# A change to a kernel

A Trainium2 kernel in Tile. Each change is traced through the code before it is run; then its result is given, and at the end why.

## The inputs

From the reference program:

~~~python
D_MODEL = 1024
BATCH = 1
SEQ = 512
DEPTH = 2
A_HEADS = 8
A_HEAD_DIM = 64
A_WIDTH = A_HEADS * A_HEAD_DIM
A_DECAY_LORA = 64
A_ICLR_LORA = 64
A_VRES_LORA = 32
A_GATE_LORA = 128
A_GN_EPS = 64e-5
B_HEADS = 8
B_NOPE_DIM = 64
B_ROPE_DIM = 32
B_V_DIM = 64
B_Q_RANK = 384
B_KV_RANK = 256
B_WIDTH = B_HEADS * B_V_DIM
ROPE_THETA = 10000.0
Q_BLOCK = 128
C_HEADS = 4
C_EXPAND = 128
C_HEAD_DIM = 128
C_FDIM = C_HEADS * C_EXPAND
C_WIDTH = C_HEADS * C_HEAD_DIM
C_CHUNK = 64
C_MIN_FORGET = 1e-6
D_FF = 2816
N_BRANCH = 3
MACARON_WEIGHT = 0.5
NORM_EPS = 1e-6
A_SPLITS = (A_WIDTH, A_WIDTH, A_WIDTH, A_DECAY_LORA, A_ICLR_LORA, A_GATE_LORA)
REST_SPLITS = (B_Q_RANK, B_KV_RANK, B_ROPE_DIM, C_FDIM, C_FDIM, C_WIDTH, C_WIDTH, N_BRANCH * D_MODEL)
A_COLS = sum(A_SPLITS)
N_IN = A_COLS + sum(REST_SPLITS)
kernel_name = 'hybrid_rwkv7_mla_hgrn2_macaron'
~~~

The reference program's inputs, by name, type and shape:

~~~text
x: float32 [1, 512, 1024]
positions: int32 [1, 512]
ffn1_pre_g: float32 [2, 1024]
ffn1_post_g: float32 [2, 1024]
ffn1_w_gate: float32 [2, 1024, 2816]
ffn1_w_up: float32 [2, 1024, 2816]
ffn1_w_down: float32 [2, 2816, 1024]
mix_pre_g: float32 [2, 1024]
mix_post_g: float32 [2, 1024]
w_in: float32 [2, 1024, 7584]
rwkv_mu: float32 [2, 1792]
rwkv_w0: float32 [2, 512]
rwkv_w_up: float32 [2, 64, 512]
rwkv_a0: float32 [2, 512]
rwkv_a_up: float32 [2, 64, 512]
rwkv_g_up: float32 [2, 128, 512]
rwkv_k_k: float32 [2, 512]
rwkv_k_a: float32 [2, 512]
rwkv_r_k: float32 [2, 8, 64]
rwkv_gn_g: float32 [2, 512]
rwkv_gn_b: float32 [2, 512]
rwkv_vres_down: float32 [1, 1024, 32]
rwkv_vres_mu: float32 [1, 32]
rwkv_vres_up: float32 [1, 32, 512]
rwkv_v0: float32 [1, 512]
rwkv_out: float32 [2, 512, 1024]
mla_q_norm_g: float32 [2, 384]
mla_w_uq: float32 [2, 384, 768]
mla_kv_norm_g: float32 [2, 256]
mla_w_ukv: float32 [2, 256, 1024]
mla_out: float32 [2, 512, 1024]
hgrn_lower_bounds: float32 [2, 512]
hgrn_norm_g: float32 [2, 128]
hgrn_out: float32 [2, 512, 1024]
w_o: float32 [2, 1024, 1024]
ffn2_pre_g: float32 [2, 1024]
ffn2_post_g: float32 [2, 1024]
ffn2_w_gate: float32 [2, 1024, 2816]
ffn2_w_up: float32 [2, 1024, 2816]
ffn2_w_down: float32 [2, 2816, 1024]
~~~

## The kernel

This version passes the check below. Parts that the changes do not touch are left out, as marked.

~~~python
from contextlib import ExitStack, contextmanager
import math
from functools import partial
from itertools import chain
import numpy as np
import concourse.bass as bass
import concourse.tile as tile
from concourse import mybir
from concourse._compat import with_exitstack
F32 = mybir.dt.float32
F32R = mybir.dt.float32r
I32 = mybir.dt.int32
AF = mybir.ActivationFunctionType
ALU = mybir.AluOpType
AX = mybir.AxisListType
PSUM = bass.MemoryType.PSUM
DRAM = bass.MemoryType.DRAM
P = 128
D = 1024
T = 512
L = 2
NT = T // P
KD = D // P
FF = 2816
NF = FF // P
EPS = 1e-6
CH = 64
NC = T // CH
GN_EPS = 64e-5
KS = 2.0 ** 10
DECAY = math.exp(-0.5)
VEC = {}
# ... lines 33 to 40 left out
NVEC = _r + 5
CONST = {}
# ... lines 43 to 48 left out
NCONST = _c
BANKS = {"pj": (0, 1), "a": (2, 3, 4), "z": (5,), "n": (6,), "y": (7,), "all": tuple(range(8)),
         "t0": (0, 1), "t1": (2, 3), "t2": (4, 5), "t3": (6, 7)}
PLAIN = 2
PUMP = {
# ... lines 54 to 57 left out
def make_consts():
    c = np.zeros((P, NCONST), np.float32)
    def put(name, a):
        s, n = CONST[name]
        c[:a.shape[0], s:s + n] = a
# ... lines 63 to 65 left out
    put("ident", np.eye(P))
    put("tri", np.where(t < 64, s % 64 < t, s % 64 <= t % 64))
    put("ones64", same64)
    put("ones", np.ones((P, P)))
    put("ident64", (s % 64) == (np.arange(64)[None, :]))
    put("scan", np.broadcast_to((np.arange(256) % 64 != 0), (P, 256)))
    put("base", ((s // 8) == (t // 8)) & (s <= t))
    for h in (16, 8):
# ... lines 74 to 79 left out
    put("freq", np.tile(inv, 8)[:, None])
    put("sign", np.where((i % 64 >= 32) & (i % 64 < 48), -1.0, 1.0)[:, None])
    return c
class Core:
    def __init__(self, ctx, tc, args, consts):
# ... lines 85 to 87 left out
        self.sb = ctx.enter_context(tc.tile_pool(name="sb", bufs=1))
        self.dram = ctx.enter_context(tc.tile_pool(name="scratch", bufs=1, space=DRAM))
        self.banks = ctx.enter_context(tc.tile_pool(name="ps", bufs=1, space=PSUM))
# ... lines 91 to 93 left out
        self.tile([P, 96], "pad0")
        self.cst = self.tile([P, -(-NCONST // 128) * 128], "consts")
        self.nc.sync.dma_start(out=self.cst[:, :P], in_=consts[:, :P])
        self.mhalf = self.tile([P, 1], "mhalf")
        self.gn_eps, self.eps = self.tile([P, 1], "gneps"), self.tile([P, 1], "eps")
        for _ in range(4):
            self.tile([P, 2], "ss", bufs=4), self.tile([P, 1], "rs", bufs=4)
        self.tile([P, 40], "pad1")
        self.nc.gpsimd.memset(self.mhalf, -0.5)
    def name(self, base):
        self.n += 1
        return f"{base}_{self.n}"
    def tile(self, shape, tag, dt=F32, bufs=1):
        return self.sb.tile(list(shape), dt, tag=tag, name=self.name(tag), bufs=bufs)
    def t2(self, dt=F32, shape=(P, T)):
        return self.tile(shape, "t", dt, bufs=7)
    def m4(self, shape, dt=F32):
        return self.tile(shape, "m", dt, bufs=4)
    def slot(self, i, shape=(P, 4, T), dt=F32):
        return self.tile(shape, f"s{i}", dt)
    def psum(self, use, shape=(P, 512)):
        banks = BANKS[use]
        i = self.turn.get(use, 0)
        self.turn[use] = i + 1
        tag = f"b{banks[i % len(banks)]}"
        return self.banks.tile(list(shape), F32, tag=tag, name=self.name(tag))
    def c(self, name, rows=P):
        s, n = CONST[name]
        return self.cst[:rows, s:s + n]
    def vec(self, name, l, j=0, n=1):
        r, k = VEC[name]
        return self.vt[:, r + l * k + j:r + l * k + j + n]
    def setup(self):
# ... lines 127 to 141 left out
        self.vt = self.tile([P, P], "vt")
        ps = self.psum("a", (P, P))
        self.transpose(ps, rows)
        nc.vector.tensor_copy(self.vt, ps)
        nc.gpsimd.memset(self.gn_eps, GN_EPS)
        nc.gpsimd.memset(self.eps, EPS)
        self.ones, self.ones64 = self.tile([P, P], "ones", F32R), self.tile([P, P], "ones64", F32R)
        nc.vector.tensor_copy(self.ones, self.c("ones"))
        nc.vector.tensor_copy(self.ones64, self.c("ones64"))
        r, k = VEC["rwkv_mu"]
        self.omu = self.tile([P, L * k + 1], "omu")
        nc.vector.tensor_scalar(self.omu[:, :L * k], self.vt[:, r:r + L * k], -1.0, 1.0, op0=ALU.mult, op1=ALU.add)
        r, k = VEC["rwkv_vres_mu"]
        nc.vector.tensor_scalar(self.omu[:, L * 14:], self.vt[:, r:r + 1], -1.0, 1.0, op0=ALU.mult, op1=ALU.add)
        r, k = VEC["rwkv_k_k"]
        self.k_k = self.tile([P, L * k], "kk")
        nc.vector.tensor_scalar(self.k_k, self.vt[:, r:r + L * k], KS, None, op0=ALU.mult)
        r, k = VEC["rwkv_k_a"]
        self.oka = self.tile([P, L * k], "oka")
        nc.vector.tensor_scalar(self.oka, self.vt[:, r:r + L * k], -1.0, 1.0, op0=ALU.mult, op1=ALU.add)
    def chunk_sums(self, x):
        for i in range(2):
            c = slice(256 * i, 256 * i + 256)
            self.nc.vector.tensor_tensor_scan(x[:, c], self.c("scan"), x[:, c], 0.0, op0=ALU.mult, op1=ALU.add)
    def transpose(self, out, x):
        self.nc.tensor.transpose(out, x, self.c("ident"))
    def split(self, hi, lo, src):
        self.nc.scalar.copy(hi, src)
        self.nc.vector.tensor_sub(lo, src, hi.bitcast(F32))
    def sums(self, ones, x):
        ps, hi, lo = self.psum("a"), self.t2(F32R), self.t2(F32R)
        self.split(hi, lo, x)
        self.nc.tensor.matmul(ps, ones, hi, start=True, stop=False)
        self.nc.tensor.matmul(ps, ones, lo, start=False, stop=True)
        return ps
    def zeros_after(self, x):
        z = self.tile([P, 1], "z0", bufs=2)
        self.nc.vector.tensor_scalar(z, x[:, 0:1], 0.0, None, op0=ALU.mult)
        return z
    def load(self, src, kc, cols, row0=0, col0=0):
        st = self.tile([P, kc, cols], "ws", bufs=2)
        self.nc.sync.dma_start(out=st, in_=src[row0:row0 + kc * P, col0:col0 + cols].rearrange("(k p) c -> p k c", p=P))
        return st
    def wtiles(self, shape):
        return self.tile(shape, "wh", F32R, bufs=3), self.tile(shape, "wl", F32R, bufs=3)
    def part(self, st, slot=None):
        if slot is None:
            hi, lo = self.wtiles(st.shape)
        else:
            both = self.slot(slot, (P, 2, *st.shape[1:]), F32R)
            hi, lo = both[:, 0], both[:, 1]
        self.split(hi, lo, st)
        return hi, lo
    def columns(self, src, kc, cols, col0=0):
        st = self.load(src, kc, cols, col0=col0)
        for s in range(cols // P):
            yield self.part(st[:, :, s * P:(s + 1) * P])
    def mm3(self, out, whi, wlo, xhi, xlo, start, stop, **kw):
        nc = self.nc
        nc.tensor.matmul(out, whi, xhi, start=start, stop=False, **kw)
        nc.tensor.matmul(out, whi, xlo, start=False, stop=False, **kw)
        nc.tensor.matmul(out, wlo, xhi, start=False, stop=stop, **kw)
    def proj(self, ps, w, xhi, xlo, kc=KD):
        wh, wl = w
        for k in range(kc):
            self.mm3(ps, wh[:, k, :], wl[:, k, :], xhi[:, k, :], xlo[:, k, :], k == 0, k == kc - 1)
    def spill(self, ps, dst):
        f = self.tile(ps.shape, "f", bufs=2)
        self.nc.scalar.copy(f, ps)
        self.nc.sync.dma_start(out=dst, in_=f)
    def bcast_gain(self, g):
        t = self.m4((P, D))
        self.nc.sync.dma_start(out=t, in_=g.rearrange("(o d) -> o d", o=1).broadcast_to([P, D]))
        return t
    def rstd(self, halves, w=1.0, beside=lambda i: None):
        nc = self.nc
        ss, r = self.tile([P, 2], "ss", bufs=4), self.tile([P, 1], "rs", bufs=4)
        for i, x in enumerate(halves):
            nc.scalar.activation(self.t2(), x, AF.Square, scale=1.0 / (32.0 * w), accum_out=ss[:, i:i + 1])
            beside(i)
        nc.gpsimd.tensor_scalar(r, ss[:, 0:1], ss[:, 1:2], EPS / (w * w), op0=ALU.add, op1=ALU.add)
        nc.gpsimd.tensor_tensor(r, r, self.mhalf, op=ALU.pow)
        return r
    HALVES = (slice(0, 512), slice(512, 1024))
    def norm(self, h, g, xn):
        r = self.rstd([h[:, c] for c in self.HALVES])
        for c in self.HALVES:
            self.nc.vector.scalar_tensor_tensor(xn[:, c], h[:, c], r, g[:, c], op0=ALU.mult, op1=ALU.mult)
    def spread(self, xn, t, xhi, xlo):
        for half in range(2):
            pt = self.psum(f"t{t}", (P, 4, P))
            for k in range(4):
                kk = half * 4 + k
                self.transpose(pt[:, k, :], xn[:, kk * P:(kk + 1) * P])
            self.split(xhi[:, half * 4:half * 4 + 4, t * P:(t + 1) * P], xlo[:, half * 4:half * 4 + 4, t * P:(t + 1) * P], pt)
    def postnorm(self, h, y, g, w, yg):
        nc = self.nc
        r = self.rstd(y, w, lambda i: nc.vector.tensor_mul(yg[:, self.HALVES[i]], y[i], g[:, self.HALVES[i]]))
        for c in self.HALVES:
            nc.vector.scalar_tensor_tensor(h[:, c], yg[:, c], r, h[:, c], op0=ALU.mult, op1=ALU.add)
class Rwkv:
    def lora_weights(self, l):
        nc = self.nc
        wa = self.t2()
        nc.sync.dma_start(out=wa[0:64, :], in_=self.a["rwkv_w_up"][l])
        nc.sync.dma_start(out=wa[64:128, :], in_=self.a["rwkv_a_up"][l])
        return wa
    def mix(self, dst, ps, mu, omu):
        nc = self.nc
        nc.scalar.activation(dst, ps, AF.Identity, scale=omu)
        nc.vector.scalar_tensor_tensor(dst[:, 1:], ps[:, :T - 1], mu, dst[:, 1:], op0=ALU.mult, op1=ALU.add)
    def rwkv_proj(self, l, xhi, xlo, vres=None):
        nc = self.nc
        S = self.S = {}
        S["lora"], S["gl"] = self.t2(), self.t2()
        S["r"], S["k"], S["v"] = self.slot(0), self.slot(1), self.slot(2)
        rkv = (S["r"], S["k"], S["v"])
        of = lambda f: [partial(f, p, l) for p in range(4)]
        sq, keys, rs, vs = of(self.prep_k), of(self.prep_keys), of(self.prep_r), of(self.prep_v)
        then = {13: (partial(self.prep_lora, l),), 4: sq[0:1], 5: sq[1:2], 6: sq[2:3], 7: (sq[3], partial(self.prep_norms, l)),
# ... lines 262 to 265 left out
        for c in (6, 2, 3, 0, 1, 4, 5):
            for s, w in enumerate(self.columns(self.a["w_in"][l], KD, 256, col0=c * 256)):
                j = 2 * c + s
                ps = self.psum("pj")
# ... lines 270 to 274 left out
                late = then.get(j, ())
                self.pump("A0", j)
        for f in late:
            f()
        nc.sync.dma_start(out=self.yd, in_=S["v"])
    def prep_lora(self, l):
        nc = self.nc
        S = self.S
# ... lines 283 to 290 left out
        for p in range(4):
            for q, dst, bias in ((slice(0, 64), sw, "rwkv_w0"), (slice(64, 128), a, "rwkv_a0")):
                ps = self.psum("a")
                self.mm3(ps, *(y[q, p * P:(p + 1) * P] for y in w), *(y[q] for y in x), True, True)
                nc.scalar.activation(dst[:, p, :], ps, AF.Sigmoid, bias=self.vec(bias, l, p))
        for p in range(4):
            self.chunk_sums(sw[:, p, :])
    def prep_k(self, p, l):
        nc = self.nc
        S = self.S
        if p == 0:
            S["kk"] = self.slot(7)
            S["k_k"] = lambda p: self.k_k[:, 4 * l + p:4 * l + p + 1]
        sq = self.t2()
        nc.scalar.activation(sq, S["k"][:, p, :], AF.Square, scale=S["k_k"](p))
        ps = self.sums(self.ones64, sq)
        nc.vector.tensor_scalar(S["kk"][:, p, :], ps, 1e-24 * KS * KS, None, op0=ALU.max)
    def prep_norms(self, l):
        nc = self.nc
        S = self.S
        kk = S["kk"]
        nc.scalar.activation(kk, kk, AF.Ln)
        nc.scalar.activation(kk, kk, AF.Exp, scale=-0.5)
        self.DL = self.tile([P, 4, NC], "DL")
        S["AR"] = [self.slot(4 + i, (P, 2, 2, T)) for i in range(2)]
        S["BK"] = [self.slot(8 + i, (P, 2, NT, 4, CH)) for i in range(2)]
    def prep_keys(self, p, l):
        nc = self.nc
        S = self.S
        k, sw, a, kk = S["k"], S["sw"], S["a"], S["kk"]
        ch = lambda x: x.rearrange("p (c x) -> p c x", x=CH)
        tu = lambda x: x.rearrange("p (t u x) -> p t u x", u=2, x=CH)
        nc.vector.scalar_tensor_tensor(kk[:, p, :], k[:, p, :], S["k_k"](p), kk[:, p, :], op0=ALU.mult, op1=ALU.mult)
        al, d = S["AR"][p // 2][:, p % 2, 0], S["AR"][p // 2][:, p % 2, 1]
        bk = S["BK"][p // 2][:, p % 2]
        di = self.t2()
        nc.scalar.activation(d, sw[:, p, :], AF.Exp, scale=-DECAY)
        nc.scalar.activation(di, sw[:, p, :], AF.Exp, scale=DECAY)
        nc.vector.tensor_mul(ch(al)[:, :, 1:], ch(kk[:, p])[:, :, 1:], ch(d)[:, :, :CH - 1])
        nc.scalar.copy(ch(al)[:, :, 0:1], ch(kk[:, p])[:, :, 0:1])
        nc.vector.tensor_mul(kk[:, p], kk[:, p], a[:, p])
        nc.vector.tensor_mul(bk[:, :, 0::3, :], tu(kk[:, p]), tu(di))
        nc.scalar.activation(a[:, p, :], a[:, p, :], AF.Identity, scale=self.vec("rwkv_k_a", l, p), bias=self.oka[:, 4 * l + p:4 * l + p + 1])
        nc.vector.tensor_mul(k[:, p, :], k[:, p, :], a[:, p, :])
        nc.vector.tensor_mul(bk[:, :, 1:3, :], tu(k[:, p]), tu(di))
        nc.gpsimd.tensor_copy(self.DL[:, p], ch(d)[:, :, CH - 1])
    def prep_r(self, p, l):
        nc = self.nc
        S = self.S
        r, k, rho = S["r"], S["k"], S["AR"][p // 2][:, p % 2, 1]
        nc.vector.tensor_mul(rho, r[:, p, :], rho)
        nc.vector.scalar_tensor_tensor(r[:, p, :], r[:, p, :], self.vec("rwkv_r_k", l, p), k[:, p, :], op0=ALU.mult, op1=ALU.mult)
    def prep_v(self, p, l):
        nc = self.nc
        S = self.S
        r, v, vres = S["r"], S["v"], S["vres"]
        if p == 0:
            S["vn"] = self.slot(10, (P, NT, T))
            if vres is not None:
                S["vup"] = self.t2()
                nc.sync.dma_start(out=S["vup"][32:64, :], in_=self.a["rwkv_vres_up"][0])
        if vres is not None:
            ps = self.psum("a")
            nc.tensor.matmul(ps, S["vup"][32:64, p * P:(p + 1) * P], vres[32:64, :], start=True, stop=True)
            sg, vf = self.t2(), self.t2()
            nc.sync.dma_start(out=vf, in_=self.v_first[:, p, :])
            nc.scalar.activation(sg, ps, AF.Sigmoid, bias=self.vec("rwkv_v0", 0, p))
            nc.vector.tensor_sub(vf, vf, v[:, p, :])
            nc.vector.tensor_mul(sg, sg, vf)
            nc.vector.tensor_add(v[:, p, :], v[:, p, :], sg)
        elif l == 0:
            nc.sync.dma_start(out=self.v_first[:, p, :], in_=v[:, p, :])
        vs = self.t2(shape=(P, NT, 2, CH))
        for u in range(2):
            nc.scalar.copy(vs[:, :, 1 - u, :], v[:, p].rearrange("p (t u x) -> p t u x", u=2, x=CH)[:, :, u, :])
        ps = self.psum("a", (P, NT, 2, CH))
        for t in range(NT):
            self.transpose(ps[:, t].rearrange("p e x -> p (e x)"), vs[:, t].rearrange("p u x -> p (u x)"))
        mean = self.tile([P, 2 * NT], "mean", bufs=2)
        nc.vector.tensor_reduce(mean, ps.rearrange("p t e x -> p (t e) x"), axis=AX.X, op=ALU.add)
        nc.vector.scalar_tensor_tensor(S["vn"][:, :, p * P:(p + 1) * P].rearrange("p t (e x) -> p t e x", x=CH),
                                       mean.rearrange("p (t e) -> p t e", e=2).unsqueeze(3).broadcast_to([P, NT, 2, CH]), -1.0 / CH,
                                       ps, op0=ALU.mult, op1=ALU.add)
        ps = self.sums(self.ones64, r[:, p, :])
        nc.vector.tensor_mul(v[:, p, :], v[:, p, :], ps)
    def rwkv_invert(self):
        nc = self.nc
        S = self.S
        GM = S["GM"] = [self.slot(i, (P, 2, NC, P)) for i in (0, 1, 6, 7)]
        ad = self.m4((P, 4, 2, NT, 32))
        mask = self.c("tri").unsqueeze(1).broadcast_to([P, 4, P])
        for p in range(4):
            self.pump("A4", p)
            for i in range(2):
                ps = [self.psum("a", (P, 4, P)) for _ in range(2)]
                for c in range(4):
                    cc = 4 * i + c
                    for e in range(2):
                        q = slice(64 * e, 64 * e + 64)
                        bk = S["BK"][p // 2][q, p % 2].rearrange("p t z x -> p (t z x)")
                        nc.tensor.matmul(ps[e][:, c, :], bk[:, P * cc:P * cc + P], S["AR"][p // 2][q, p % 2, :, cc * CH:(cc + 1) * CH],
                                         start=True, stop=True)
                for e in range(2):
                    nc.vector.tensor_mul(GM[p][:, e, 4 * i:4 * i + 4, :], ps[e], mask)
            for b in range(4):
                q = slice(32 * b, 32 * b + 32)
                nc.scalar.copy(ad[q, p], GM[p][q, :, b // 2::2, 32 * (b % 2):32 * (b % 2) + 32])
        ac = [self.m4((P, 32, 32)) for _ in range(2)]
        nc.vector.transpose(out=ac[0], in_=ad.rearrange("p a e t x -> p x (a e t)"))
        a, tmp = ac
        ti = self.m4((P, 32, 32))
        nc.gpsimd.memset(ti, 0.0)
        nc.gpsimd.memset(ti.rearrange("p s t -> p (s t)")[:, ::33], 1.0)
        for j in range(31):
            if j % 4 == 0:
                self.pump("A9", j // 4)
            n, m = j + 1, 31 - j
            acol = a[:, j + 1:, j].unsqueeze(1).broadcast_to([P, n, m])
            trow = ti[:, :n, j].unsqueeze(2).broadcast_to([P, n, m])
            nc.vector.tensor_mul(tmp[:, :n, :m], acol, trow)
            nc.vector.tensor_sub(ti[:, :n, j + 1:], ti[:, :n, j + 1:], tmp[:, :n, :m])
        td, tu = self.m4((P, 32, 32)), self.m4((P, 32, 32))
        nc.vector.transpose(out=td.rearrange("p n t -> p t n"), in_=ti.rearrange("p s t -> p t s"))
        nc.vector.transpose(out=tu.rearrange("p n s -> p s n"), in_=ti)
        S["tt"] = [self.slot(2, (P, 16, P)), self.slot(3, (P, 16, P))]
        for i in range(2):
            tt = S["tt"][i]
            nc.gpsimd.memset(tt, 0.0)
            for b in range(4):
                q = slice(32 * b, 32 * b + 32)
                nc.scalar.copy(tt[q, :, q], td[q, 16 * i:16 * i + 16, :])
            self.pump("A5", i)
            n21, x = self.psum("a", (P, 16, 32)), self.t2(shape=(P, 16, 32))
            for half in range(2):
                for n in range(16):
                    h, t = 4 * i + n // 4, n % 4
                    for u in range(2):
                        up, dn = slice(64 * u, 64 * u + 32), slice(64 * u + 32, 64 * u + 64)
                        if half == 0:
                            nc.tensor.matmul(n21[dn, n, :], GM[h // 2][up, h % 2, 2 * t + u, 32:64], tu[up, 16 * i + n, :],
                                             start=True, stop=True, tile_position=(64 * u, 64 * u + 32))
                        else:
                            nc.tensor.matmul(n21[up, n, :], x[dn, n, :], tt[dn, n, dn], start=True, stop=True,
                                             tile_position=(64 * u + 32, 64 * u))
                for u in range(2):
                    up, dn = slice(64 * u, 64 * u + 32), slice(64 * u + 32, 64 * u + 64)
                    if half == 0:
                        nc.scalar.copy(x[dn], n21[dn])
                    else:
                        nc.scalar.activation(tt[up, :, dn], n21[up], AF.Copy, scale=-1.0)
        for p in range(4):
            self.pump("A6", p)
            bk = S["BK"][p // 2][:, p % 2].rearrange("p t z x -> p (t z x)")
            tmp = [self.t2() for _ in range(2)]
            for i in range(2):
                dl = self.DL[:, p, 4 * i:4 * i + 4].unsqueeze(2).broadcast_to([P, 4, P])
                nc.vector.tensor_mul(tmp[i].rearrange("p (c x) -> p c x", x=P), bk[:, 512 * i:512 * i + 512].rearrange("p (c x) -> p c x", x=P), dl)
            for i in range(2):
                ps = self.psum("a", (P, 4, P))
                for c in range(4):
                    self.transpose(ps[:, c, :], tmp[i][:, c * P:(c + 1) * P])
                nc.scalar.copy(bk[:, 512 * i:512 * i + 512].rearrange("p (c x) -> p c x", x=P), ps)
    def rwkv_scan(self, l):
        nc = self.nc
        S = self.S
        GM, vn = S["GM"], S["vn"]
        U = [slice(0, 64), slice(64, 128)]
        al = lambda p: S["AR"][p // 2][:, p % 2, 0]
        rho = lambda p: S["AR"][p // 2][:, p % 2, 1]
        bk = lambda p, c: S["BK"][p // 2][:, p % 2].rearrange("p t (u z) x -> p (t u) (z x)", u=2)[:, c]
        gv = [self.m4((P, 2, 2, NT, CH)) for _ in range(2)]
        for p in range(4):
            self.pump("A7", p)
            ps = self.psum("a", (P, 2, NT, CH))
            for e in range(2):
                h = 2 * p + e
                for t in range(NT):
                    for u in range(2):
                        nc.tensor.matmul(ps[U[u], e, t, :], GM[p][U[1 - u], e, 2 * t + u, 0:64], vn[U[1 - u], t, 64 * h:64 * h + 64], start=True, stop=True)
            nc.scalar.copy(gv[p // 2][:, p % 2], ps)
        for c in range(NC):
            self.pump("A8", c)
            t, u = c // 2, c % 2
            ck = slice(c * CH, (c + 1) * CH)
            zv = self.t2(shape=(P, 4, 2, CH))
            nc.scalar.copy(zv[U[1 - u]], vn[U[1 - u], t].rearrange("p (h e x) -> p h e x", e=2, x=CH))
            if c == 0:
                rhs = lambda p, e: gv[p // 2][U[0], p % 2, e, 0, :]
            else:
                r = self.t2(shape=(P, 4, 2, CH))
                ps = [self.psum("a", (P, 4, CH)) for _ in range(2)]
                for p in range(4):
                    for e in range(2):
                        nc.tensor.matmul(ps[e][U[u], p, :], al(p)[U[e], ck], st[U[e], 0, p, :], start=True, stop=True)
                for i in range(2):
                    for e in range(2):
                        nc.vector.tensor_add(r[U[u], 2 * i:2 * i + 2, e, :], ps[e][U[u], 2 * i:2 * i + 2, :], gv[i][U[u], :, e, t, :])
                rhs = lambda p, e: r[U[u], p, e, :]
            z = self.psum("z", (P, 4, 2, CH))
            for p in range(4):
                for e in range(2):
                    h = 2 * p + e
                    nc.tensor.matmul(z[U[u], p, e, :], S["tt"][h // 4][U[u], (h % 4) * 4 + t, U[u]], rhs(p, e), start=True, stop=True)
            nc.scalar.activation(zv[U[u]], z[U[u]], AF.Copy, scale=-1.0)
            y = self.psum("y", (P, 4, CH))
            if c < NC - 1:
                ns = self.psum("n", (P, 4, CH))
                for p in range(4):
                    for e in range(2):
                        nc.tensor.matmul(ns[U[e], p, :], bk(p, c)[:, 64 * e:64 * e + 64], zv[:, p, e, :], start=True, stop=True)
                new = self.t2(shape=(P, 2, 4, CH))
                if c == 0:
                    nc.vector.tensor_copy(new[:, 0], ns)
                else:
                    nc.vector.tensor_add(new[:, 0], ns, st[:, 1])
                if c < NC - 2:
                    nc.vector.tensor_mul(new[:, 1], new[:, 0], self.DL[:, :, c + 1:c + 2].broadcast_to([P, 4, CH]))
            for p in range(4):
                for e in range(2):
                    nc.tensor.matmul(y[U[e], p, :], zv[:, p, e, :], GM[p][:, e, c, 64:], start=p == 0, stop=c == 0 and p == 3)
            if c:
                for p in range(4):
                    for e in range(2):
                        nc.tensor.matmul(y[U[e], p, :], st[U[e], 0, p, :], rho(p)[U[e], ck], start=False, stop=p == 3)
            for i in range(2):
                nc.scalar.copy(S["AR"][i][:, :, 1, ck], y[:, 2 * i:2 * i + 2, :])
            if c < NC - 1:
                st = new
        return [rho(p) for p in range(4)]
    def rwkv_post(self, l, ps, ys, gup):
        nc = self.nc
        sqs = []
        for p, ysb in zip(ps, ys):
            sq = self.t2()
            nc.scalar.activation(sq, ysb, AF.Square)
            var = self.sums(self.ones64, sq)
            nc.scalar.activation(sq, var, AF.Ln, bias=self.gn_eps, scale=1.0 / CH)
            sqs.append(sq)
        zero = self.zeros_after(sq)
        for p, ysb, sq in zip(ps, ys, sqs):
            bv = self.t2()
            nc.sync.dma_start(out=bv, in_=self.yd[:, p, :])
            nc.scalar.activation(sq, sq, AF.Exp, scale=-0.5, bias=zero)
            nc.vector.scalar_tensor_tensor(ysb, ysb, self.vec("rwkv_gn_g", l, p), sq, op0=ALU.mult, op1=ALU.mult)
            nc.vector.scalar_tensor_tensor(bv, ysb, self.vec("rwkv_gn_b", l, p), bv, op0=ALU.add, op1=ALU.add)
            g = self.psum("a")
            nc.tensor.matmul(g, gup[:, p * P:(p + 1) * P], self.S["gl"], start=True, stop=True)
            nc.vector.tensor_mul(bv, g, bv)
            nc.sync.dma_start(out=self.yd[:, p, :], in_=bv)
    def rwkv(self, l):
        self.rwkv_invert()
        gup = self.m4((P, T))
        self.nc.sync.dma_start(out=gup, in_=self.a["rwkv_g_up"][l])
        self.rwkv_post(l, range(4), self.rwkv_scan(l), gup)
class Hgrn:
    def hgrn_bounds(self):
        nc = self.nc
        x = [self.vec("hgrn_lower_bounds", l, 0, 4) for l in range(L)]
        e = [self.tile([P, 4], f"lbe{l}") for l in range(L)]
        m = self.tile([P, 4], "lbm")
        nc.vector.tensor_max(m, x[0], x[1])
        for l in range(L):
            nc.vector.tensor_sub(e[l], x[l], m)
            nc.scalar.activation(e[l], e[l], AF.Exp)
        nc.vector.tensor_add(m, e[0], e[1])
# ... lines 556 to 559 left out
        run = self.tile([P, 4], "lbr")
        nc.vector.tensor_copy(run, e[0])
        for l in range(L):
            if l:
                nc.vector.tensor_add(run, run, e[l])
            lb, olb = self.tile([P, 4], f"lb{l}"), self.tile([P, 4], f"olb{l}")
            nc.vector.tensor_sub(lb, run, e[0])
            nc.vector.tensor_scalar(olb, lb, -1.0, 1.0, op0=ALU.mult, op1=ALU.add)
            self.lb.append(lb)
            self.olb.append(olb)
    def hgrn_values(self, l, xhi, xlo):
# ... lines 571 to 576 left out
        for i, t in ((0, 0), (0, 1), (1, 0), (0, 2), (1, 1), (1, 2), (0, 3), (1, 3)):
            ps = self.psum("pj", (P, 256))
            tk = slice(t * P, (t + 1) * P)
            for k in range(KD):
                wh, wl = ws[i][k // 4]
# ... lines 582 to 585 left out
    def hgrn_proj(self, l):
        for c in (0, 1, 2, 3, 6, 7):
            for s, w in enumerate(self.columns(self.a["w_in"][l], KD, 256, col0=2464 + 256 * c)):
                ps = self.psum("pj")
                self.proj(ps, w, self.xhi, self.xlo)
                self.spill(ps, self.cd[c // 2][:, 2 * (c % 2) + s, :])
                yield
    def hgrn(self, l):
        nc = self.nc
        q, f, vn = self.slot(0), self.slot(1), self.slot(3, (P, NT, T))
        for dst, i in ((q, 0), (f, 1), (vn, 2)):
            nc.sync.dma_start(out=dst, in_=self.cd[i])
        k, b = self.slot(4), f
# ... lines 599 to 607 left out
        for h in range(4):
            nc.vector.tensor_scalar(k[:, h, :], k[:, h, :], self.olb[l][:, h:h + 1], None, op0=ALU.mult)
            nc.vector.tensor_scalar(f[:, h, :], f[:, h, :], self.olb[l][:, h:h + 1], self.lb[l][:, h:h + 1], op0=ALU.mult, op1=ALU.add)
        nc.vector.tensor_scalar(f, f, 1e-6, None, op0=ALU.max)
        norms = self.mla_norms(l)
        nc.scalar.activation(f, f, AF.Ln)
        next(norms)
        for h in range(4):
            self.chunk_sums(f[:, h, :])
        blk = lambda a, n: a.rearrange("p h (c x) -> p (h c) x", x=n)
        acc = self.slot(2, (P, 4, NT, P))
        U = [slice(0, 64), slice(64, 128)]
        def scores(lhs, rhs, mask):
            mk = self.c(mask).bitcast(I32)
            for h in range(4):
                ps = self.psum("a", (P, NT, CH))
                for t in range(NT):
                    for u in range(2):
                        tk = slice(t * P + u * CH, t * P + u * CH + CH)
                        nc.tensor.matmul(ps[U[u], t, :], lhs[:, h, tk], rhs[:, h, tk], start=True, stop=True)
                for u in range(2):
                    nc.vector.copy_predicated(acc[U[u], h, :, U[u]], mk[U[u], U[u]].unsqueeze(1).broadcast_to([CH, NT, CH]), ps[U[u]])
        nc.gpsimd.memset(acc, 0.0)
        xq, xk = self.slot(5), self.slot(7)
        ref = blk(b, 8)[:, :, 3:4].broadcast_to([P, T // 2, 8])
        nc.vector.tensor_sub(blk(xq, 8), blk(b, 8), ref)
        nc.scalar.activation(xk, xq, AF.Exp, scale=-1.0)
# ... lines 635 to 638 left out
        scores(xk, xq, "base")
        for i, n in enumerate((32, 16, 8)):
            xs = self.slot((8, 5, 7)[i])
            m = 4 * T // (2 * n)
            ref = blk(b, 2 * n)[:, :, n - 1:n].broadcast_to([P, m, n])
            lo = lambda a: blk(a, 2 * n)[:, :, :n]
            up = lambda a: blk(a, 2 * n)[:, :, n:]
            nc.vector.tensor_sub(lo(xs), ref, lo(b))
            nc.vector.tensor_sub(up(xs), up(b), ref)
            nc.scalar.activation(xs, xs, AF.Exp)
            nc.vector.tensor_mul(lo(xs), lo(xs), lo(k))
            nc.vector.tensor_mul(up(xs), up(xs), up(q))
            self.pump("C0")
            if n < 32:
                scores(xs, xs, f"lv{n}")
                continue
            for h in range(4):
                ps = self.psum("a", (P, NT, 32))
                for t in range(NT):
                    for u in (0, 64):
                        s = t * P + u
                        nc.tensor.matmul(ps[u:u + 32, t, :], xs[:, h, s:s + 32], xs[:, h, s + 32:s + 64], start=True, stop=True, tile_position=(0, u))
                for u in (0, 64):
                    nc.vector.tensor_copy(acc[u:u + 32, h, :, u + 32:u + 64], ps[u:u + 32])
        self.pump("C1")
        kx, qx = self.slot(8), self.slot(5)
        last = blk(b, CH)[:, :, CH - 1:CH]
        nc.vector.tensor_sub(blk(kx, CH), last.broadcast_to([P, 4 * NC, CH]), blk(b, CH))
        nc.scalar.activation(kx, kx, AF.Exp)
        nc.vector.tensor_mul(kx, kx, k)
# ... lines 669 to 671 left out
        for h in range(4):
            ps = self.psum("a", (P, NT, P))
            for t in range(NT):
                self.transpose(ps[:, t, :], kx[:, h, t * P:(t + 1) * P])
            nc.scalar.copy(kn[:, h], ps)
        st = [self.slot(4, (P, 2, NC, P)), self.slot(8, (P, 2, NC, P))]
        state = lambda h, c: st[h // 2][:, h % 2, c, :]
        for t in range(NT):
            self.pump("C2", 2 * t)
            cs = (2 * t, 2 * t + 1) if t < NT - 1 else (2 * t,)
            pss = [self.psum("n" if c % 2 else "z", (P, 4, P)) for c in cs]
            for h in range(4):
                for c, ps in zip(cs, pss):
                    r = slice(64 * (c % 2), 64 * (c % 2) + 64)
                    nc.tensor.matmul(ps[:, h], kn[r, h, t, :], vn[r, t, h * P:(h + 1) * P], start=True, stop=True)
            for c, ps in zip(cs, pss):
                for h in range(4):
                    if c == 0:
                        nc.vector.tensor_copy(state(h, 1), ps[:, h])
                    else:
                        e = b[:, h, c * CH + CH - 1:(c + 1) * CH]
                        nc.vector.scalar_tensor_tensor(state(h, c + 1), state(h, c), e, ps[:, h], op0=ALU.mult, op1=ALU.add)
        y, rs = self.slot(9), []
        for h in range(4):
            self.pump("C3", h)
            o = self.psum("y" if h % 2 else "n")
            for t in range(NT):
                nc.tensor.matmul(o[:, t * P:(t + 1) * P], vn[:, t, h * P:(h + 1) * P], acc[:, h, t, :], start=True, stop=False)
                for c in (2 * t, 2 * t + 1):
                    if c:
                        nc.tensor.matmul(o[:, c * CH:(c + 1) * CH], state(h, c), qx[:, h, c * CH:(c + 1) * CH], start=False, stop=c % 2 == 1)
            nc.scalar.copy(y[:, h, :], o)
            sq = self.t2()
            nc.scalar.activation(sq, o, AF.Square, scale=P ** -0.5)
# ... lines 706 to 709 left out
        for h in range(4):
            nc.scalar.activation(rs[h], rs[h], AF.Exp, scale=-0.5, bias=zero)
            nc.vector.tensor_mul(g[:, h, :], g[:, h, :], rs[h])
            nc.vector.scalar_tensor_tensor(y[:, h, :], y[:, h, :], self.vec("hgrn_norm_g", l), g[:, h, :], op0=ALU.mult, op1=ALU.mult)
        return y
def parts(c, bits):
    out = []
    for b in bits:
        e = math.floor(math.log2(abs(c))) + 1
        q = 2.0 ** (e - b)
        v = math.floor(c / q) * q
        out.append(v)
        c -= v
    return out + [c]
class Mla:
    def rope_table(self):
        nc = self.nc
        R = slice(0, 128)
# ... lines 728 to 731 left out
        x2, n2, lo2, pi = b2[:, 0, :], b2[:, 1, :], b3[:, 0, :], b3[:, 1, :].bitcast(I32)
        nc.sync.dma_start(out=pi, in_=self.a["positions"].broadcast_to([P, T]))
        v.tensor_copy(x, pi)
        v.tensor_scalar(x, x, self.c("freq")[R], None, op0=ALU.mult)
        M = 12582912.0
        def nearest(n, x, period):
            v.tensor_scalar(n, x, 1.0 / period, M, op0=ALU.mult, op1=ALU.add)
            v.tensor_scalar(n, n, M, None, op0=ALU.subtract)
        def less(x, n, c):
            v.scalar_tensor_tensor(x, n, -c, x, op0=ALU.mult, op1=ALU.add)
        tau = 2 * math.pi
        def reduce(x, n, lo):
            p1, p2, p3 = parts(tau * 2 ** 11, (12, 12))
            nearest(n, x, tau * 2 ** 11)
            less(x, n, p1)
            less(x, n, p2)
            less(lo, n, p3)
            p1, p2, p3 = parts(tau, (12, 12))
            nearest(n, x, tau)
            less(x, n, p1)
            less(x, n, p2)
            less(lo, n, p3)
        p1, p2, p3 = parts(tau * 2 ** 21, (16, 16))
        nearest(n, x, tau * 2 ** 21)
        less(x, n, p1)
        v.tensor_scalar(x2, n, -p2, None, op0=ALU.mult)
        v.tensor_scalar(lo, n, -p3, None, op0=ALU.mult)
        reduce(x, n, lo)
        reduce(x2, n2, lo)
# ... lines 761 to 765 left out
        v.tensor_scalar(x, x, 3.1415925, -3.1415925, op0=ALU.min, op1=ALU.max)
        for C in (slice(0, 32), slice(64, 96)):
            v.scalar_tensor_tensor(b[C, 1, :], b[C, 0, :], -1.0, b[C, 0, :], op0=ALU.mult, op1=ALU.max)
            v.tensor_scalar(b[C, 0, :], b[C, 1, :], -1.0, math.pi / 2, op0=ALU.mult, op1=ALU.add)
        self.rope = self.tile([P, T], "rope")
        nc.scalar.activation(self.rope, x, AF.Sin, scale=self.c("sign"))
        bf = mybir.dt.bfloat16
        self.ident16, self.causal16 = self.tile([P, P], "ident16", bf), self.tile([P, P], "causal16", bf)
        v.tensor_copy(self.ident16, self.c("ident"))
        v.tensor_copy(self.causal16, self.c("causal"))
    def kr_proj(self, l, xhi, xlo, vdown=None):
        nc = self.nc
        st = self.tile([P, KD, 64], "ws", bufs=2)
        rows = lambda a: a.rearrange("(k p) c -> p k c", p=P)
        nc.sync.dma_start(out=st[:, :, 0:32], in_=rows(self.a["w_in"][l][:, 2432:2464]))
        nc.sync.dma_start(out=st[:, :, 32:64], in_=rows(vdown if vdown is not None else self.a["w_in"][l][:, 2432:2464]))
# ... lines 782 to 784 left out
        ps = self.psum("pj")
        self.proj(ps, (hi, lo), xhi, xlo)
        vres = None
        if vdown is not None:
            vres = self.t2()
            q = slice(32, 64)
            self.mix(vres[q], ps[q], self.vec("rwkv_vres_mu", 0)[q], self.omu[q, L * 14:])
        m = self.t2()
        nc.vector.tensor_mul(m[64:], ps[64:], self.rope[64:])
        ps = self.psum("a")
        nc.tensor.matmul(ps, self.c("fold")[64:], m[64:], start=True, stop=True)
        self.kr = self.tile([P, T], "kr")
        nc.scalar.copy(self.kr, ps)
        return vres
    def mla_proj(self, l):
        for i in range(3):
            for s, w in enumerate(self.columns(self.a["w_in"][l], KD, 256 if i < 2 else P, col0=1792 + 256 * i)):
                ps = self.psum("pj")
                self.proj(ps, w, self.xhi, self.xlo)
                self.spill(ps, self.bd[:, 2 * i + s, :])
                yield
    def mla_norms(self, l):
# ... lines 807 to 825 left out
        for r, (x, g) in zip(rs, groups):
            nc.scalar.activation(r, r, AF.Exp, scale=-0.5)
            for i in range(len(x)):
                nc.vector.scalar_tensor_tensor(x[i], x[i], self.vec(g, l, i), r, op0=ALU.mult, op1=ALU.mult)
        yield
    def mla(self, l):
# ... lines 832 to 838 left out
        vn = self.slot(5, (P, NT, T))
        N = [slice(0, 64), slice(64, 128)]
        for g in range(4):
            self.pump("B0", g)
            st = self.tile([P, 3, 2, 96], "ws", bufs=2)
# ... lines 844 to 876 left out
        for h in range(8):
# ... lines 878 to 883 left out
            mx = self.tile([P, NT], "mx", bufs=2)
            sm = self.tile([P, NT], "sm", bufs=2)
# ... lines 886 to 915 left out
    def __init__(self, make):
        self.make = make
    def __missing__(self, i):
        self[i] = self.make(i)
        return self[i]
class Trunk(Rwkv, Hgrn, Mla, Core):
    def gate_up(self, l, n, chunk):
# ... lines 923 to 945 left out
        for c in range(1, FF // 256):
# ... lines 947 to 955 left out
            else:
                if c == PLAIN:
                    A = self.token_sums()
# ... lines 959 to 963 left out
    def token_sums(self):
        nc = self.nc
        U = (slice(0, 256), slice(256, 512))
        at = lambda i, j: (self.xhi[:, 4 * j:4 * j + 4, U[i]], self.xlo[:, 4 * j:4 * j + 4, U[i]])
        whole = lambda hi, lo: (hi.bitcast(F32), lo.bitcast(F32))
        S = {"A11": at(0, 0), "A12": at(0, 1), "A22": at(1, 1)}
# ... lines 970 to 976 left out
        def put(name, i, x):
            both = self.slot(i, (P, 2, 4, 256), F32R)
            self.split(both[:, 0], both[:, 1], x)
            S[name] = both[:, 0], both[:, 1]
# ... lines 981 to 989 left out
    def seven(self, S, g, u, dst):
# ... lines 991 to 993 left out
        ps = [self.psum("all", (P, 2, 256)) for _ in range(3)]
        started = set()
        def product(i, w, x):
            wh, wl = self.part(w)
            xh, xl = S[x]
            for s in range(2):
                f = slice(s * P, (s + 1) * P)
                for k in range(4):
                    self.mm3(ps[i][:, s], wh[:, k, f], wl[:, k, f], xh[:, k], xl[:, k], i not in started, s == 1 and k == 3,
                             skip_group_check=True)
                    started.add(i)
        def keep(i):
            x = self.t2(shape=(P, 2, 256))
            nc.scalar.copy(x, ps[i])
            return x
# ... lines 1009 to 1031 left out
    def rows(self, acc, half, t, w, x, first, last):
        (wh, wl), (hh, hl) = w, x
        tk, cl = slice(t * P, (t + 1) * P), slice(half * 512, half * 512 + 512)
        self.mm3(acc[half], hh[:, tk], hl[:, tk], wh[:, cl], wl[:, cl], first, last)
# ... lines 1036 to 1050 left out
        after = []
# ... lines 1052 to 1058 left out
        self.after = after
    def catch_up(self):
        if self.after:
            self.after.pop(0)()
    def hs(self, t):
        return self.h[t // 2][:, t % 2, :]
    def between(self, t, y, g, w, gn, then=lambda t: None):
        xn = self.m4((P, D))
        self.postnorm(self.hs(t), y, g, w, xn)
        then(t)
        self.norm(self.hs(t), gn, xn)
        return lambda: self.spread(xn, t, self.xhi, self.xlo)
# ... lines 1071 to 1073 left out
        def chunk(hid, j, n):
            if n < 0:
                hh, hl = self.t2(F32R), self.t2(F32R)
            else:
                if n % 2 == 0:
                    late.append(self.slot(6 + n // 2, dt=F32R))
                hh, hl = late[-1][:, 2 * (n % 2)], late[-1][:, 2 * (n % 2) + 1]
            self.split(hh, hl, hid[j // 4][:, j % 4, :])
            return hh, hl
# ... lines 1083 to 1088 left out
        def done(t, y):
            if last:
                xn = self.m4((P, D))
                self.postnorm(self.hs(t), y, g, 0.5, xn)
                for c in (slice(0, 512), slice(512, 1024)):
                    nc.sync.dma_start(out=self.out[t * P:(t + 1) * P, c], in_=self.hs(t)[:, c])
                return lambda: None
            return self.between(t, y, g, 0.5, gn, (lambda t: nc.sync.dma_start(out=self.hd[t], in_=self.hs(t))) if n == 1 else (lambda t: None))
        self.down(NF, self.a[f"ffn{n}_w_down"][l], lambda j, n: chunk(hid, j, n) if j else self.begun, (0, 1, 2, 5), done)
    def gates(self, l):
        for j in range(3):
            for d in range(0, KD, 2):
                for s, w in enumerate(self.columns(self.a["w_in"][l], KD, 256, col0=4512 + j * D + d * P)):
                    ps = self.psum("pj")
                    self.proj(ps, w, self.xhi, self.xlo)
                    self.spill(ps, self.gd[j][:, d + s, :])
                    yield
    def fill_to(self, total):
        while self.filled < total:
            next(self.fill)
            self.filled += 1
    def pump(self, place, i=0):
        n = PUMP[place]
        self.fill_to(min(self.filled + (n if isinstance(n, int) else n[i % len(n)]), 41))
# ... lines 1113 to 1165 left out
    def run(self, out):
# ... lines 1167 to 1169 left out
        self.hd = self.dram.tile([NT, P, D], F32, name="hd")
        self.yd = self.dram.tile([P, 4, T], F32, name="yd")
        self.bd = self.dram.tile([P, 5, T], F32, name="bd")
        self.cd = [self.dram.tile([P, 4, T], F32, name=f"cd{i}") for i in range(4)]
        self.gd = [self.dram.tile([P, KD, T], F32, name=f"gd{j}") for j in range(3)]
        self.v_first = self.dram.tile([P, 4, T], F32, name="vfirst")
        self.xhi = self.tile([P, KD, T], "xhi", F32R)
        self.xlo = self.tile([P, KD, T], "xlo", F32R)
        x = lambda t: nc.sync.dma_start(out=self.hs(t), in_=self.a["x"][0][t * P:(t + 1) * P, :])
        x(0)
        self.first = [self.tile([P, KD, 256], "ws", bufs=2)]
# ... lines 1181 to 1192 left out
        self.after = []
# ... lines 1194 to 1198 left out
def kernel_body(ctx: ExitStack, tc: tile.TileContext, args, consts: bass.AP, out: bass.AP):
    Trunk(ctx, tc, args, consts).run(out)
def kernel(**inputs):
# ... lines 1202 to 1205 left out
    args = {k: nc.dram_tensor(f"in_{k}_dram", a.shape, mybir.dt.from_np(a.dtype), kind="ExternalInput").ap()
            for k, a in ((k, arrays[f"in_{k}_dram"]) for k in inputs)}
    arrays["consts_dram"] = make_consts()
    consts = nc.dram_tensor("consts_dram", (P, NCONST), F32, kind="ExternalInput").ap()
    out = nc.dram_tensor("out_0_dram", (T, D), F32, kind="ExternalOutput").ap()
# ... lines 1211 to 1215 left out
~~~

## The check

Each version is built for the chip and then run in the instruction-level simulator with its race detector on. The run must end, and the outputs must be finite and agree with the reference within bounds. A version can fail by a data race, a semaphore race, a deadlock, NaN or inf, wrong values, a read of memory that it has not written, or a refusal by the build. The simulator fills memory that was never written with NaN and refuses most reads of bytes that still belong to an earlier tile. Tile gives a tile its slot at its first write; tiles of one tag take their slots in the order in which the code first writes them, while other ready work may be reordered; a deadlock over slots is found when the kernel is built.

## Change 1, to the kernel above

~~~diff
--- before.py
+++ after.py
@@ -376,36 +376,52 @@
     def rwkv_invert(self):
         nc = self.nc
         S = self.S
-        GM = S["GM"] = [self.slot(i, (P, 2, NC, P)) for i in (0, 1, 6, 7)]
+        G = S["G"] = [self.slot(i) for i in (0, 1, 6, 7)]
+        U = [slice(0, 64), slice(64, 128)]
+        alpha = lambda x: x.rearrange("p (e t x) -> p e t x", e=2, x=CH)
+        by8 = lambda x: x.rearrange("p (c x) -> p c x", x=CH)
         ad = self.m4((P, 4, 2, NT, 32))
-        mask = self.c("tri").unsqueeze(1).broadcast_to([P, 4, P])
+        mask = [self.c("tri")[:, o].unsqueeze(1).broadcast_to([P, NC, CH]) for o in U]
+        def product(out, p, e, c, z, i):
+            bk = S["BK"][p // 2][U[e], p % 2].rearrange("p t z x -> p (t z) x")
+            nc.tensor.matmul(out[U[z]], bk[:, 2 * c + z, :], S["AR"][p // 2][U[e], p % 2, i, c * CH:(c + 1) * CH], start=True, stop=True)
         for p in range(4):
             self.pump("A4", p)
-            for i in range(2):
-                ps = [self.psum("a", (P, 4, P)) for _ in range(2)]
-                for c in range(4):
-                    cc = 4 * i + c
-                    for e in range(2):
-                        q = slice(64 * e, 64 * e + 64)
-                        bk = S["BK"][p // 2][q, p % 2].rearrange("p t z x -> p (t z x)")
-                        nc.tensor.matmul(ps[e][:, c, :], bk[:, P * cc:P * cc + P], S["AR"][p // 2][q, p % 2, :, cc * CH:(cc + 1) * CH],
-                                         start=True, stop=True)
+            ps = self.psum("a", (P, 2, NT, CH))
+            for c in range(NC):
                 for e in range(2):
-                    nc.vector.tensor_mul(GM[p][:, e, 4 * i:4 * i + 4, :], ps[e], mask)
+                    product(ps[:, e, c // 2, :], p, e, c, c % 2, 0)
+            nc.vector.tensor_mul(by8(G[p][:, 0]), ps.rearrange("p e t x -> p (e t) x"), mask[0])
             for b in range(4):
                 q = slice(32 * b, 32 * b + 32)
-                nc.scalar.copy(ad[q, p], GM[p][q, :, b // 2::2, 32 * (b % 2):32 * (b % 2) + 32])
+                nc.scalar.copy(ad[q, p], alpha(G[p][:, 0])[q, :, :, 32 * (b % 2):32 * (b % 2) + 32])
         ac = [self.m4((P, 32, 32)) for _ in range(2)]
-        nc.vector.transpose(out=ac[0], in_=ad.rearrange("p a e t x -> p x (a e t)"))
+        nc.vector.transpose(out=ac[0].rearrange("p s t -> p t s"), in_=ad.rearrange("p a e t x -> p x (a e t)"))
         a, tmp = ac
         ti = self.m4((P, 32, 32))
         nc.gpsimd.memset(ti, 0.0)
         nc.gpsimd.memset(ti.rearrange("p s t -> p (s t)")[:, ::33], 1.0)
+        def finish(p, i, ps):
+            nc.scalar.copy(by8(G[p][:, i]), ps)
+            nc.gpsimd.tensor_tensor(by8(G[p][:, i]), by8(G[p][:, i]), mask[i > 1], op=ALU.mult)
+        for p in range(4):
+            ps = self.psum("a", (P, 2, NT, CH))
+            for c in range(NC):
+                for e in range(2):
+                    product(ps[:, e, c // 2, :], p, e, c, 1 - c % 2, 0)
+            finish(p, 1, ps.rearrange("p e t x -> p (e t) x"))
+            ps = [self.psum("a", (P, NC, CH)) for _ in range(2)]
+            for c in range(NC):
+                for z in range(2):
+                    for e in range(2):
+                        product(ps[e][:, c, :], p, e, c, z, 1)
+            for e in range(2):
+                finish(p, 2 + e, ps[e])
         for j in range(31):
             if j % 4 == 0:
                 self.pump("A9", j // 4)
             n, m = j + 1, 31 - j
-            acol = a[:, j + 1:, j].unsqueeze(1).broadcast_to([P, n, m])
+            acol = a[:, j, j + 1:].unsqueeze(1).broadcast_to([P, n, m])
             trow = ti[:, :n, j].unsqueeze(2).broadcast_to([P, n, m])
             nc.vector.tensor_mul(tmp[:, :n, :m], acol, trow)
             nc.vector.tensor_sub(ti[:, :n, j + 1:], ti[:, :n, j + 1:], tmp[:, :n, :m])
@@ -427,7 +443,7 @@
                     for u in range(2):
                         up, dn = slice(64 * u, 64 * u + 32), slice(64 * u + 32, 64 * u + 64)
                         if half == 0:
-                            nc.tensor.matmul(n21[dn, n, :], GM[h // 2][up, h % 2, 2 * t + u, 32:64], tu[up, 16 * i + n, :],
+                            nc.tensor.matmul(n21[dn, n, :], alpha(G[h // 2][:, 0])[up, h % 2, t, 32:64], tu[up, 16 * i + n, :],
                                              start=True, stop=True, tile_position=(64 * u, 64 * u + 32))
                         else:
                             nc.tensor.matmul(n21[up, n, :], x[dn, n, :], tt[dn, n, dn], start=True, stop=True,
@@ -453,7 +469,9 @@
     def rwkv_scan(self, l):
         nc = self.nc
         S = self.S
-        GM, vn = S["GM"], S["vn"]
+        G, vn = S["G"], S["vn"]
+        kappa = [G[p][:, 1].rearrange("p (e t x) -> p e t x", e=2, x=CH) for p in range(4)]
+        gr = lambda p, e, c: G[p][:, 2 + e, c * CH:(c + 1) * CH]
         U = [slice(0, 64), slice(64, 128)]
         al = lambda p: S["AR"][p // 2][:, p % 2, 0]
         rho = lambda p: S["AR"][p // 2][:, p % 2, 1]
@@ -466,7 +484,7 @@
                 h = 2 * p + e
                 for t in range(NT):
                     for u in range(2):
-                        nc.tensor.matmul(ps[U[u], e, t, :], GM[p][U[1 - u], e, 2 * t + u, 0:64], vn[U[1 - u], t, 64 * h:64 * h + 64], start=True, stop=True)
+                        nc.tensor.matmul(ps[U[u], e, t, :], kappa[p][U[1 - u], e, t, :], vn[U[1 - u], t, 64 * h:64 * h + 64], start=True, stop=True)
             nc.scalar.copy(gv[p // 2][:, p % 2], ps)
         for c in range(NC):
             self.pump("A8", c)
@@ -507,7 +525,7 @@
                     nc.vector.tensor_mul(new[:, 1], new[:, 0], self.DL[:, :, c + 1:c + 2].broadcast_to([P, 4, CH]))
             for p in range(4):
                 for e in range(2):
-                    nc.tensor.matmul(y[U[e], p, :], zv[:, p, e, :], GM[p][:, e, c, 64:], start=p == 0, stop=c == 0 and p == 3)
+                    nc.tensor.matmul(y[U[e], p, :], zv[:, p, e, :], gr(p, e, c), start=p == 0, stop=c == 0 and p == 3)
             if c:
                 for p in range(4):
                     for e in range(2):
~~~

### Trace

1. The hunks in order.
- Hunk 1a: `GM` (slots 0, 1, 6, 7, shape (P, 2, NC, P)) becomes `G`, same slots, shape (P, 4, T). Helpers `alpha`, `by8`, `mask[0..1]`, `product` are added.
- Hunk 1b: the first `p` loop fills one "a" PSUM tile (P, 2, NT, CH) per `p`, masks it into `G[p][:, 0]` and copies diagonal blocks to `ad`.
- Hunk 1c: the DVE transpose writes `ac[0]` through "p s t -> p t s".
- Hunk 1d: `finish` (ScalarE copy, GpSimd multiply) and a second `p` loop fill `G[p][:, 1..3]` from three "a" tiles per `p`.
- Hunk 1e: `acol` reads `a[:, j, j + 1:]`.
- Hunks 2 to 5: the `n21`, `gv` and `y` matmuls read `alpha`, `kappa`, `gr` in place of `GM`.

2. SBUF space. (P, 4, T) is 2048 fp32, 8 KiB per partition; (P, 2, 8, 128) was also 2048. No new pool tile appears, and the "m" tiles `ad`, `ac[0]`, `ac[1]`, `ti` keep their order.

3. Values of `product`. Old `GM[p][:, e, cc]` had as partitions the 128 columns `bk[:, P*cc : P*cc+P]`, two z-blocks, and as columns `AR[.., 0:2, chunk cc]`. In "(t z) x" there are 16 blocks of 64, and block `2*c + z` is half z of that old slice, landing on `out[U[z]]` as before.
- First loop, z = c % 2, i = 0. c=0: block 0, partitions 0-63, t=0. c=1: block 3, partitions 64-127, t=0. c=7: block 15, partitions 64-127, t=3. Within one t, blocks 0 and 3 are the `0::3` blocks of `prep_keys`. The old `ad` copy read `b // 2::2`, so partition half u held chunk 2t+u, columns 0:64. `alpha` holds exactly that.
- Plane 1, z = 1 - c % 2: c=0 on partitions 64-127, c=1 on 0-63. The reader `kappa[p][U[1 - u], e, t, :]` replaces `GM[p][U[1 - u], e, 2 * t + u, 0:64]`; for u=0 that is chunk 2t on the upper half, which matches.
- Planes 2+e hold both z for chunk c against i=1, and `gr(p, e, c)` equals `GM[p][:, e, c, 64:]`.
- Masks: `mask[0]` is `tri[:, 0:64]`, used for plane 0 and for `finish(p, 1, ...)` where `i > 1` is False. `mask[1]` serves planes 2 and 3, matching the old column halves.
Every plane is written over all 128 partitions and 512 columns before the scan reads it.

4. The transpose. `ac[0].rearrange("p s t -> p t s")` stores at `a[p, s, t]` what used to be at `a[p, t, s]`, so `a[:, j, j + 1:]` is the old `a[:, j + 1:, j]`. At j=0 it has 31 elements and m=31; at j=30 it has 1 and m=1. The output is a permutation of element steps inside a partition, dim 0 untouched, and all 1024 elements are written. The two edits cancel.

5. `finish`. ScalarE reads PSUM, which is legal. GpSimd reads `G` and `cst`, both SBUF, fp32, shape [128, 8, 64] with a zero step on the mask. The copy-then-multiply order is a read-after-write on one tile that Tile tracks. The GpSimd neighbours just before it are the two memsets of `ti`, another tile. Contention with DVE over the shared port only blocks for an instruction's length.

6. Slots of "a". Banks are (2, 3, 4), one buffer per tag. Each `p` of the second loop takes three tiles, on three different banks, and each is released by its own ScalarE copy, which needs only that tile's matmuls and a `G` tile already first written in the first loop. `G` takes slots 0, 1, 6, 7 at the same point in the code as `GM`. No cycle forms among the printed lines.

7. PSUM banks and row tiles in the first loop. In `product`, `lhsT` and `rhs` both start at `U[e]`, with K=64. The Trainium skill, "TensorE: Matmul & The Clock Gate", says the row position comes from where the operands start in SBUF and the column position from where the output starts in PSUM, and that matmuls in distinct row groups run concurrently. So e=0 is row tile 0 and e=1 is row tile 64.
- The tile is (P, 2, NT, CH) = 512 fp32 = 2 KiB, one bank.
- p=0, c=0, e=0: row tile 0 writes partitions 0-63, columns 0:64.
- p=0, c=0, e=1, the next instruction: row tile 64 writes partitions 0-63, columns 256:320, same bank, same quadrants 0 and 1.
- c=3: the pair lands on partitions 64-127, columns 64:128 and 320:384. c=7: columns 192:256 and 448:512.
Does anything keep the two apart? The Trainium skill, "PSUM — Partial Sum Buffer", says different row tiles may not access one bank at the same time, that software must synchronise them, and that such writes into one bank × quadrant raised the collision error at 4 or more fp32 columns; here there are 64. Tile gives two TensorE instructions queue order only, which orders start and end but permits overlap. No printed line adds a wait. The removed code avoided this with `ps = [self.psum("a", (P, 4, P)) for _ in range(2)]` and `ps[e]`, one bank per row tile; that separation went with the removed block.

8. Does the passing `gv` loop contradict step 7? It writes one tile with `ps[U[u], e, t, :]` from operands on `U[1 - u]`. There row tile 64 always writes quadrants 0-1 and row tile 0 always writes quadrants 2-3, so no bank × quadrant is shared by two row tiles. In the new loop the row tile follows e while the quadrant follows c % 2, so both row tiles hit every quadrant. The cases differ, and the finding stands.

9. The second loop. The plane-1 tile repeats the pattern: for c=0, e=0 and e=1 both write partitions 64-127 of one bank. The planes 2+e use `ps[e]`, one bank per row tile, with z choosing the column tile; these are safe.

10. Written-bits. Every `product` has `start=True, stop=True`, so nothing accumulates and a cleared bit leaves data intact. The `n21` matmul keeps its `tile_position` and [32, 32] operands.

11. Left out: `rwkv_proj`, `prep_lora`, `mixers`, `make_consts` and the `PUMP` table are partly unprinted; the finding does not rest on them.

12. Weighing. Values, coverage, space, engines and slots close. One fault remains: back-to-back TensorE writes from row tiles 0 and 64 into one bank and the same quadrants, first at p=0, c=0 of layer 0's `rwkv_invert`, again in the plane-1 tile. It is present on every schedule because the two matmuls are adjacent with no wait. The forecast is a PSUM bank conflict reported as a data race, with a smaller chance that the build refuses it first or that it goes unflagged.

Verdict before the run: it fails with a data race (chance of passing: 14 in 100).

### Result

The version failed with a data race.

~~~text
PsumBankConflict: PSUM bank conflict (core 0): PE WRITE(b3_670_4725) and the earlier PE WRITE(b3_670_4725) both use PSUM bank 3, partitions 0-31, and nothing orders them: the earlier instruction is PE instruction #3106 and engine PE is only synchronized with PE instructions through #3081. PSUM collision: two Tensor Engine matmuls from different row tiles (stationary operands at SBUF partitions 0 and 64, tiling mode 64x64) write the same PSUM bank quadrant (partitions 0-63 and 0-63) without ordering. The PE array runs different row tiles of one tiling mode concurrently; on trn2 this is NRT error 1004 (PSUM_COLLISION) at 4 or more fp32 columns per matmul and silently wrong sums at 1-2 columns.
Prior Instruction I-4726 :  PE Matmult wait:S[DVE_49]>=416 out=[dt.float32@b3_670_4725_set:[[512, 64], [1, 64]]] in=[dt.float32@s4_569_4107_set:[[2048, 64], [1, 64]], dt.float32@s8_571_4109_set:[[2048, 64], [1, 64]]] start_tensor_calc=True stop_tensor_calc=True tile_size=(64, 64) tile_position=(0, 0) 
Current Instruction I-4727 :  PE Matmult out=[dt.float32@b3_670_4725_set+256:[[512, 64], [1, 64]]] in=[dt.float32@s4_569_4107_set+131072:[[2048, 64], [1, 64]], dt.float32@s8_571_4109_set+131072:[[2048, 64], [1, 64]]] start_tensor_calc=True stop_tensor_calc=True tile_size=(64, 64) tile_position=(64, 0) 
~~~

## Trying a fix

Step 7 found this fault and step 9 its twin. I-4726 and I-4727 are its pair for e=0 and e=1: bank 3, columns 0:64 and 256:320 (`+256`), both partitions 0-63, at tile_position (0, 0) and (64, 0). Each e needs its own bank, in both loops.

~~~diff
--- before.py
+++ after.py
@@ -388,9 +388,10 @@
         for p in range(4):
             self.pump("A4", p)
-            ps = self.psum("a", (P, 2, NT, CH))
+            ps = [self.psum("a", (P, NT, CH)) for _ in range(2)]
             for c in range(NC):
                 for e in range(2):
-                    product(ps[:, e, c // 2, :], p, e, c, c % 2, 0)
-            nc.vector.tensor_mul(by8(G[p][:, 0]), ps.rearrange("p e t x -> p (e t) x"), mask[0])
+                    product(ps[e][:, c // 2, :], p, e, c, c % 2, 0)
+            for e in range(2):
+                nc.vector.tensor_mul(by8(G[p][:, 0])[:, NT * e:NT * e + NT, :], ps[e], mask[0][:, :NT, :])
             for b in range(4):
                 q = slice(32 * b, 32 * b + 32)
@@ -402,13 +403,15 @@
         nc.gpsimd.memset(ti, 0.0)
         nc.gpsimd.memset(ti.rearrange("p s t -> p (s t)")[:, ::33], 1.0)
-        def finish(p, i, ps):
-            nc.scalar.copy(by8(G[p][:, i]), ps)
+        def finish(p, i, *ps):
+            n = NC // len(ps)
+            for k, x in enumerate(ps):
+                nc.scalar.copy(by8(G[p][:, i])[:, n * k:n * k + n, :], x)
             nc.gpsimd.tensor_tensor(by8(G[p][:, i]), by8(G[p][:, i]), mask[i > 1], op=ALU.mult)
         for p in range(4):
-            ps = self.psum("a", (P, 2, NT, CH))
+            ps = [self.psum("a", (P, NT, CH)) for _ in range(2)]
             for c in range(NC):
                 for e in range(2):
-                    product(ps[:, e, c // 2, :], p, e, c, 1 - c % 2, 0)
-            finish(p, 1, ps.rearrange("p e t x -> p (e t) x"))
+                    product(ps[e][:, c // 2, :], p, e, c, 1 - c % 2, 0)
+            finish(p, 1, *ps)
             ps = [self.psum("a", (P, NC, CH)) for _ in range(2)]
             for c in range(NC):
~~~

Each tile now receives one row tile, and two consecutive turns of "a" name different banks. Reuse of a bank waits for the DVE or ScalarE read of its last tile. Every half-bank tile is still written on all 128 partitions and 256 columns before its reader. The second loop now takes four tiles on three banks, but their readers need nothing later, so no cycle should form. Remaining risks are a later fault hidden so far and the slice of the broadcast mask. Chance of passing: 86 in 100.

The patched version passed the check.

The run confirms that the conflict is gone and that four "a" tiles per `p` on three banks build without deadlock. The patch cures the fault: each tile receives matmuls of one row tile. It gives up the full-bank tile and its single evacuation, since each plane 0 or 1 now takes two half-bank tiles and two reads. The plane-1 hunks were not tested alone, and the patched version was not run on a chip.

## Why change 1 failed

The Trainium skill, "PSUM — Partial Sum Buffer", decides the case: different row tiles may not access one bank at once, and software must keep them apart. Its measured error status is for such writes at 4 or more fp32 columns; here there are 64, so a chip would be harmed too. Before the change `ps[e]` gave each row tile its own bank.

The trace in hindsight. Step 7 decided it, and the result settles step 12's doubts: the build accepted the kernel and the conflict was flagged. That the pair is p=0, c=0 follows from its operands, `s4` and `s8` at column offset 0 (`AR[0]` and `BK[0]`, p % 2 = 0); that it is layer 0 is likely, not stated. Step 3's `tri` halves rested partly on left-out `make_consts` lines; the patched version keeps the same masks and passes. Step 8 clears the `gv` loop by quadrant; that loop passes the simulator, but the skill page's quoted vendor rule speaks of the whole bank, so the chip case stays open. The plane-1 site of step 9 was mended without its failure having been run.

To carry over. When a change regroups matmul outputs into fewer PSUM tiles, list, for each pair of matmuls with no wait between them, adjacent or not, the operands' start partition, the bank and the output quadrants. Writes of one bank × quadrant from two row tiles of one tiling mode must be kept apart by a wait or an explicit drain, or by separate banks. Under Tile, give each row tile its own PSUM tile, since Tile gives TensorE pairs queue order only; this also meets the vendor's rule for the whole bank.
